# A change to a kernel

A Trainium2 kernel in raw Bass. Each change is traced through the code before it is run; then its result is given, and at the end why.

## The inputs

From the reference program:

~~~python
D_MODEL = 2048
BATCH = 1
SEQ = 256
DEPTH = 1
CHUNK = 64
Q_BLOCK = 128
MLA_HEADS = 16
QK_NOPE = 128
QK_ROPE = 64
V_HEAD = D_MODEL // MLA_HEADS
Q_LORA = 512
KV_LORA = 256
ROPE_THETA = 10000.0
CONV_CH = 1024
CONV_WIDTH = 31
MEM_LEN = 256
MEM_HEADS = 4
MEM_HEAD_DIM = D_MODEL // MEM_HEADS
D_FF = ((-(-8 * D_MODEL // 3)) + 255) // 256 * 256
N_IN = Q_LORA + KV_LORA + QK_ROPE + 2 * CONV_CH + 2 * D_MODEL
EPS = 1e-6
NEG_INF = -1e30
kernel_name = "hybrid_mla_conformer_gated_block"
_drawn_inputs = setup_inputs
def setup_inputs(seed: int = 0) -> dict:
    key = jax.random.key(seed)
    ks = jax.random.split(key, 32)
    f32 = jnp.float32
    L = DEPTH
    def w(k, shape, fan_in):
        return jax.random.normal(k, shape, f32) * (fan_in ** -0.5)
    def gain(k, shape):
        return 1.0 + 0.02 * jax.random.normal(k, shape, f32)
    def bias(k, shape):
        return 0.02 * jax.random.normal(k, shape, f32)
    x = jax.random.normal(ks[0], (BATCH, SEQ, D_MODEL), f32)
    mem = jax.random.normal(ks[1], (BATCH, MEM_LEN, D_MODEL), f32)
    offset = jax.random.randint(ks[2], (BATCH, 1), 0, 4096, dtype=jnp.int32)
    positions = (offset + jnp.arange(SEQ, dtype=jnp.int32)[None, :]).astype(jnp.int32)
    return {
        "x": x,
        "mem": mem,
        "positions": positions,
        "norm_mix": gain(ks[3], (L, D_MODEL)),
        "w_in": w(ks[4], (L, D_MODEL, N_IN), D_MODEL),
        "b_conv_in": bias(ks[5], (L, 2 * CONV_CH)),
        "norm_cq": gain(ks[6], (L, Q_LORA)),
        "w_uq": w(ks[7], (L, Q_LORA, MLA_HEADS * (QK_NOPE + QK_ROPE)), Q_LORA),
        "norm_ckv": gain(ks[8], (L, KV_LORA)),
        "w_ukv": w(ks[9], (L, KV_LORA, MLA_HEADS * (QK_NOPE + V_HEAD)), KV_LORA),
        "w_dw": w(ks[10], (L, CONV_WIDTH, CONV_CH), CONV_WIDTH),
        "b_dw": bias(ks[11], (L, CONV_CH)),
        "ln_conv_g": gain(ks[12], (L, CONV_CH)),
        "ln_conv_b": bias(ks[13], (L, CONV_CH)),
        "w_pw2": w(ks[14], (L, CONV_CH, D_MODEL), CONV_CH),
        "b_pw2": bias(ks[15], (L, D_MODEL)),
        "w_o": w(ks[16], (L, D_MODEL, D_MODEL), D_MODEL),
        "norm_cross": gain(ks[17], (L, D_MODEL)),
        "norm_mem": gain(ks[18], (L, D_MODEL)),
        "w_q_mem": w(ks[19], (L, D_MODEL, D_MODEL), D_MODEL),
        "w_kv_mem": w(ks[20], (L, D_MODEL, 2 * D_MODEL), D_MODEL),
        "w_o_mem": w(ks[21], (L, D_MODEL, D_MODEL), D_MODEL),
        "norm_ffn": gain(ks[22], (L, D_MODEL)),
        "w_gate": w(ks[23], (L, D_MODEL, D_FF), D_MODEL),
        "w_up": w(ks[24], (L, D_MODEL, D_FF), D_MODEL),
        "w_down": w(ks[25], (L, D_FF, D_MODEL), D_FF),
        "norm_final": gain(ks[26], (D_MODEL,)),
    }
def setup_inputs(seed=0):
    import zlib
    import numpy as np
    out = dict(_drawn_inputs(seed))
    spreads = {}
    factors = {'norm_mix': 6.791,
     'b_conv_in': 7.061,
     'norm_cq': 8.0,
     'norm_ckv': 8.0,
     'b_dw': 3.741,
     'ln_conv_g': 6.968,
     'ln_conv_b': 7.746,
     'b_pw2': 4.701,
     'norm_cross': 8.0,
     'norm_mem': 8.0,
     'norm_ffn': 4.021,
     'norm_final': 2.896}
    for name, (base, spread) in spreads.items():
        noise = np.random.default_rng([zlib.crc32(name.encode()), seed]).standard_normal(out[name].shape)
        drawn = base * np.exp(spread * noise) if base else spread * noise
        out[name] = __import__('jax').numpy.asarray(drawn.astype(out[name].dtype))
    for name, factor in factors.items():
        out[name] = (out[name] * factor).astype(out[name].dtype)
    return out
~~~

## The kernel

This version passes the check below. Parts that the changes do not touch are left out, as marked.

~~~python
import math
from contextlib import ExitStack
import numpy as np
import concourse.bass as bass
from concourse import mybir
F32 = mybir.dt.float32
F32R = mybir.dt.float32r
I32 = mybir.dt.int32
ACT = mybir.ActivationFunctionType
ALU = mybir.AluOpType
AX = mybir.AxisListType
ds = bass.ds
P = 128
TOK = 256
NB = TOK // P
D = 2048
DK = D // P
CH = 512
Q_LORA, KV_LORA, ROPE, NOPE, VH = 512, 256, 64, 128, 128
# ... lines 20 to 27 left out
MEM_SCALE = float(D // MEM_HEADS) ** -0.5
# ... lines 29 to 32 left out
TW = 1024
# ... lines 34 to 36 left out
COL_G = COL_U + 2 * CONV_CH
T_A, T_B, T_C = 0, 16, 48
T_E, T_D, T_F = 144, 208, 224
T_G, T_H, T_I, T_J = 256, 288, 320, 496
# ... lines 41 to 48 stand in the diff
VECS = [("norm_mix", 16), ("norm_cross", 16), ("norm_mem", 16), ("norm_ffn", 16),
        ("b_conv_in", 16), ("norm_cq", 4), ("norm_ckv", 2), ("b_dw", 8), ("ln_conv_g", 8), ("ln_conv_b", 8)]
ROW, _n = {}, 0
for _name, _rows in VECS:
# ... lines 53 to 55 left out
def program(nc, x, memT, positions, vecs, w_in, w_uq, w_ukv, w_dwT, w_pw2, b_pw2, w_o, w_q_mem, w_kv_mem,
# ... lines 57 to 64 left out
    with ctx:
        def sb(stack, name, shape, dt=F32):
            return stack.enter_context(nc.sbuf_tensor(name, shape, dt))
        def sem(name):
            return ctx.enter_context(nc.semaphore(name))
# ... lines 70 to 77 left out
        row_bc = sb(row_age, "row_bc", [P, D])
# ... lines 79 to 87 left out
        turns = sb(ctx, "turns", [P, 2, NB, 32])
# ... lines 89 to 102 left out
        xs = sb(ctx, "xs", [P, NB, D])
# ... lines 104 to 113 left out
        gates = sb(early, "gates", [P, NB, 2 * D])
# ... lines 115 to 135 left out
        crossT = [sb(later, f"crossT{j}", [P, DK, TOK], F32R) for j in range(2)]
        middle = ExitStack()
        oT = [sb(middle, f"oT{j}", [P, DK, TOK], F32R) for j in range(2)]
        memV = sb(middle, "memV", [P, NB, D])
# ... lines 140 to 144 left out
        x_f = [sb(middle, "x_f", [P, 4, TOK])[:, :, :], row_bc[:, 0:4 * TOK].rearrange("p (k t) -> p k t", t=TOK)]
# ... lines 146 to 167 left out
        turned = sem("turned")
# ... lines 169 to 202 left out
        m_scores, m_max0, m_max, m_exp, m_inv = (sem(n) for n in
            ("m_scores", "m_max0", "m_max", "m_exp", "m_inv"))
        m_norm, m_turned, m_out, m_pv, o_hi, o_done = (sem(n) for n in
# ... lines 206 to 211 stand in the diff
            ("silu_done", "act_turned", "act_hi_out", "act_lo_out"))
        x_done = sem("x_done")
        table_loaded = sem("table_loaded")
# ... lines 215 to 217 left out
        def vcol(name, k):
            return vecT[:, ds(k + ROW[name], 1)] if not isinstance(k, int) else \
                vecT[:, ROW[name] + k:ROW[name] + k + 1]
        def cols(start, n):
            return slice(start, start + n) if isinstance(start, int) else ds(start, n)
# ... lines 223 to 230 left out
        def _(sp):
            def tile(base, t, src, kt, n, ahead=0):
# ... lines 233 to 235 left out
                dst = raw[:, s, 0:kt * n].rearrange("p (k n) -> p k n", k=kt)
                sp.dma_start(dst, src).then_inc(raw_full[s], 16)
            def x_piece(lo, hi, done):
                sp.dma_start(xs[:, :, lo:hi], x_v[:, :, lo:hi]).then_inc(done, 16)
# ... lines 240 to 265 left out
            for n_chunks, col0, first in ((3, D, T_E), (4, 0, T_E + 24)):
# ... lines 267 to 270 left out
            for t in range(8):
                tile(T_E + 56, t, wkv_v[:, 2 * t:2 * t + 2, D + 3 * CH:2 * D], 2, CH)
            for w_v, n_chunks, n_tiles, first in ((wpw_v, 4, 4, T_D), (wo_v, 4, 8, T_F),
                                                  (wq_v, 4, 8, T_G), (wom_v, 4, 8, T_H)):
# ... lines 275 to 288 left out
            for b in range(NB):
                for c, ready, n in ((2, y_right, 1), (0, y_left, 1), (3, y_right, 2)):
                    at = slice(c * CH, (c + 1) * CH)
                    sp.wait_ge(ready, 2 * b + n)
                    sp.dma_start(out_v[:, b, at], xs[:, b, at]).then_inc(y_out, 16)
            sp.wait_ge(y_out, 128)
        @block.tensor
        def _(pe):
# ... lines 297 to 318 left out
            def turn_group(q, bank, blocks):
# ... lines 320 to 323 left out
                ins.then_inc(turned, 1)
            def turn_stage(q, fills):
                pe.wait_ge(stage_full, fills)
                for g in range(2):
                    turn_group(q, g, [stage[:, b, (2 * g + k) * P:(2 * g + k + 1) * P]
                                      for k in range(2) for b in range(NB)])
            def operand_ready(q):
                pe.wait_ge(turned_out[0], q + 1)
                pe.wait_ge(turned_out[1], q + 1)
# ... lines 333 to 479 left out
            def kv_products(base, chunk):
                pe.wait_ge(lo_done, base + 12)
                pe.wait_ge(acc_free[0], chunk)
                for h in range(2):
                    o = acc[:, 0, h * TOK:(h + 1) * TOK]
                    at = slice(h * (NOPE + VH), h * (NOPE + VH) + NOPE)
# ... lines 486 to 566 left out
            def pointwise(c, first):
                for t in range(4):
# ... lines 569 to 571 left out
                    if t == 2 and not first:
                        turn_stage(c + (Q_D - 1), 2 * c + 2 * S_D)
            pointwise(0, True)
            with pe.Fori(1, 4) as c:
                pointwise(c, False)
# ... lines 577 to 587 stand in the diff
                products(T_F, t, 8, mixT, 2 * t, 2, CH, C_F)
                if t == 2:
                    turn_stage(Q_D + 3, 2 * (S_D + 4))
            with pe.Fori(1, 4) as c:
                x_update(c, T_F, C_F, mixT)
            def mem_queries(h):
                turn_stage(Q_G + h - 2, 2 * (S_G + h + 1))
            def mem_scores(h):
                if h < 2:
                    pe.wait_ge(mq_lo, h + 1)
                else:
                    operand_ready(Q_G + h - 2)
# ... lines 600 to 619 left out
            def mem_values(h):
# ... lines 621 to 624 left out
                for g, bank in enumerate((ov, xt)):
                    for m in range(2):
                        for kb in range(2):
                            o = bank[:, m * TOK:(m + 1) * TOK]
                            at = slice((2 * g + m) * P, (2 * g + m + 1) * P)
                            mm(o, val_h[1][:, kb, at], probs_mT[0][:, kb, :], start=kb == 0, stop=False)
                            mm(o, val_h[0][:, kb, at], probs_mT[1][:, kb, :], start=False, stop=False)
# ... lines 632 to 641 stand in the diff
                    if c == 3 and t == 0:
                        mem_queries(2)
                    if c > 1 and t == 1:
                        mem_scores(c - 2)
# ... lines 646 to 653 left out
            for t in range(8):
                if t % 2 == 0:
                    pe.wait_ge(o_done, t + 2)
                products(T_H, t, 8, oT, 2 * t, 2, CH, C_H)
# ... lines 658 to 663 left out
                    mem_probs_turn(3)
                if t == 4:
                    mem_values(3)
# ... lines 667 to 676 stand in the diff
                for t in range(8):
                    products(i * 16 + T_I, t, 8, crossT, 2 * t, 2, CH, 2 * i + C_I)
                for t in range(8):
                    products(i * 16 + (T_I + 8), t, 8, crossT, 2 * t, 2, CH, 2 * i + (C_I + 1))
# ... lines 681 to 687 left out
            def last_tiles(base):
                for b, half in ((0, None), (1, 0), (1, 1)):
                    n = CH if half is None else CH // 2
                    o = acc[:, b, :] if half is None else tp[:, half, 0:n]
                    for t in range(20, 24):
# ... lines 693 to 696 left out
                        for k in range(kt):
                            hi, lo = (actT[j][:, k0 + k, b * P:(b + 1) * P] for j in range(2))
                            at = k * CH + (half or 0) * n
                            whi, wlo = w_hi[:, s, at:at + n], w_lo[:, s, at:at + n]
# ... lines 701 to 716 left out
        def _(act):
# ... lines 718 to 729 left out
            def turned_hi_part(g, count, dst, gain=None, scale=1.0):
                act.wait_ge(turned, count)
                if gain is None:
                    fn(dst[0].rearrange("p k t -> p (k t)"), tp[:, g, :], ACT.Copy, scale=scale)\
                        .then_inc(turned_hi, 1)
                else:
                    for k in range(2):
                        ins = fn(dst[k], tp[:, g, k * TOK:(k + 1) * TOK], ACT.Copy, scale=gain[k])
                    ins.then_inc(turned_hi, 1)
            def sum_squares(n, norm, b, c, src, scale=None):
# ... lines 740 to 742 left out
                fn(junk[:, 0:src.shape[-1]], src, ACT.Square,
                   accum_out=sq[:, norm, b, cols(c, 1)], **kw).then_inc(square_sum, 1)
# ... lines 745 to 756 left out
            def x_hi(g, name, count):
                turned_hi_part(g % 2, count, [mixT[0][:, 2 * g + k, :] for k in range(2)],
                               gain=[vcol(name, 2 * g + k) for k in range(2)])
# ... lines 760 to 786 left out
            for t in range(8):
# ... lines 788 to 791 left out
                if t == 2:
                    for g in range(2):
                        turned_hi_part(g, 2 * Q_CQ + g + 1, [cqT[0][:, 2 * g + k, :] for k in range(2)],
                                       gain=[vcol("norm_cq", 2 * g + k) for k in range(2)])
                if t == 7:
                    act.wait_ge(turned, 2 * Q_CQ + 2)
# ... lines 798 to 806 left out
            def sigmoid_turned(c, q):
                for g in range(2):
                    act.wait_ge(turned, 2 * q + g + 1)
# ... lines 810 to 814 left out
            for c in range(4):
                for t in range(8):
                    if t == 7:
                        if c == 0:
                            act.wait_ge(turned, 2 * Q_CKV + 2)
# ... lines 820 to 829 left out
                    if c == 0 and t == 5:
                        turned_hi_part(0, 2 * Q_CKV + 1, [ckvT[0][:, k, :] for k in range(2)],
                                       gain=[vcol("norm_ckv", k) for k in range(2)])
                    if c == 0 and t == 5:
                        act.wait_ge(turned, 2 * Q_CKV + 2)
# ... lines 835 to 848 left out
            def queries_out(p, q, first):
                act.wait_ge(turned, 2 * q + 1)
# ... lines 851 to 853 left out
                act.wait_ge(turned, 2 * q + 2)
                fn(qrT[:, :], tp[:, 1, 0:TOK], ACT.Copy).then_inc(turned_out[1], 1)
            def rotary_out(p, q, first):
                if not first:
                    act.wait_ge(scores_ready, 2 * p)
                for b in range(NB):
                    act.wait_ge(turned, 2 * q + (b + 1))
# ... lines 861 to 883 left out
            def operand_hi(g):
                dst, k0 = mem_rows(g)
# ... lines 886 to 888 left out
            def gate_and_pair(i, nth, parity=0, last=False):
                first = nth == 0
                for t in range(12):
# ... lines 892 to 908 left out
                    if t == 10:
# ... lines 910 to 913 left out
                        for b, dst in enumerate((knT[:, :, :].rearrange("p h t -> p (h t)"),
                                                 v_pair[parity][:, :, :, :].rearrange("p b h d -> p (b h d)"))):
                            acc_full(b, i * 3 + (C_C + 2), i * 12 + (T_C + 12))
                            fn(dst, acc[:, b, :], ACT.Copy).then_inc(kv_ready, 1)
# ... lines 918 to 939 left out
            def to_stage(chunk, last_tile, fills, read, before, norm):
                act.wait_ge(read, before)
                for b in range(NB):
                    acc_full(b, chunk, last_tile)
                    fn(stage[:, b, :], acc[:, b, :], ACT.Copy, scale=rfac[:, norm, b:b + 1]).then_inc(stage_full, 1)
                    act.wait_ge(stage_full, fills + (b + 1))
                    act.sem_inc(acc_free[b], 1)
            def keys_out(c, chunk, last_tile):
                for b in range(NB):
                    acc_full(b, chunk, last_tile)
                    fn(xs[:, b, cols(c * CH, CH)], acc[:, b, :], ACT.Copy, scale=rfac[:, R_MEM, b:b + 1])\
# ... lines 951 to 953 left out
            def values_out(c, chunk, last_tile):
                for b in range(NB):
                    acc_full(b, chunk, last_tile)
                    fn(memV[:, b, cols(c * CH, CH)], acc[:, b, :], ACT.Copy, scale=rfac[:, R_MEM, b:b + 1])\
# ... lines 958 to 984 left out
            for t in range(8):
# ... lines 986 to 990 left out
                if t == 5:
                    for j in range(CT):
# ... lines 993 to 995 left out
                        ins = fn(conv[:, j, :], bank[:, (j % 2) * TOK:(j % 2 + 1) * TOK], ACT.Silu,
                                 scale=vcol("ln_conv_g", j), bias=vcol("ln_conv_b", j)).then_inc(silu_ready, 1)
# ... lines 998 to 1009 left out
            def merged_hi(c, q, count):
                for g in range(2):
                    turned_hi_part(g, count + (g + 1), [mixT[0][:, cols(c * 4 + 2 * g, 2), :]], scale=0.5)
            def pointwise(c, first):
                for t in range(4):
                    split_hi(c * 4 + T_D, t + 4)
                    if t == 2 and not first:
                        merged_hi(c - 1, None, 2 * c + (2 * Q_D - 2))
# ... lines 1018 to 1028 stand in the diff
                    sum_squares(z + b, norm, b, c, stage[:, b, :])
            def x_part_hi(c, done, gain):
                act.wait_ge(x_turned, done + 1)
                for k in range(4):
                    ins = fn(x_f[done % 2][:, k, :], x_f[done % 2][:, k, :], ACT.Copy, scale=vcol(gain, c * 4 + k))
                ins.then_inc(x_gained, 1)
                act.wait_ge(x_gained, done + 1)
                fn(crossT[0][:, cols(c * 4, 4), :], x_f[done % 2], ACT.Copy).then_inc(x_hi_out, 1)
            def x_update(c, tile0, done, s0, z0, norm, gain):
                for t in range(8):
                    split_hi(c * 8 + tile0, t + 4)
                    if t == 6:
                        x_part_hi(c - 1, c + (done - 1), gain)
                    if t == 7:
                        x_squares(c, 2 * c + 2 * s0, 2 * c + z0, norm)
            for t in range(8):
                split_hi(T_F, t + 4)
                if t == 2:
                    merged_hi(3, None, 2 * (Q_D + 3))
                if t == 7:
                    x_squares(0, 2 * S_F, Z_F, R_CROSS)
            for c in range(1, 4):
                x_update(c, T_F, 0, S_F, Z_F, R_CROSS, "norm_cross")
            def mem_queries_hi(h):
                if h > 0:
                    act.wait_ge(m_scores, h)
                if h < 2:
                    act.wait_ge(mq_turned, h + 1)
                    fn(memqT[0][:, :, :], x_f[0], ACT.Copy).then_inc(mq_hi, 1)
                else:
                    for g in range(2):
                        turned_hi_part(g, 2 * (Q_G + h - 2) + (g + 1), [memqT[0][:, 2 * g:2 * g + 2, :]])
# ... lines 1061 to 1083 left out
                if h > 0:
                    act.wait_ge(m_pv, 2 * h)
                fn(val_h[0][:, :, :], memV[:, :, h * CH:(h + 1) * CH], ACT.Copy).then_inc(val_hi, 1)
            for t in range(8):
# ... lines 1088 to 1101 stand in the diff
                        to_stage(c + C_G, c * 8 + (T_G + 8), 2 * c + 2 * S_G,
                                 *((mq_turned, c) if c < 3 else (turned, 2 * (Q_G + 1))), R_CROSS)
                    split_hi(c * 8 + T_G, t + 4)
                    if c == 3 and t == 1:
# ... lines 1106 to 1125 left out
            for t in range(8):
                if t == 0:
                    mem_probs_hi(2)
                split_hi(T_H, t + 4)
# ... lines 1130 to 1136 left out
                if t == 3:
                    mem_probs_hi(3)
                if t == 4:
                    mem_out_hi(3)
# ... lines 1141 to 1147 stand in the diff
                for b in range(NB):
                    acc_full(b, chunk, last_tile)
                    fn(silu_g[:, b, :], acc[:, b, :], ACT.Silu, scale=rfac[:, R_FFN, b:b + 1])\
                        .then_inc(silu_done, 1)
                    act.wait_ge(silu_done, 2 * n + (b + 1))
                    act.sem_inc(acc_free[b], 1)
            def act_hi(n):
                act.wait_ge(act_turned, n + 1)
                fn(actT[0][:, cols(n * 4, 4), :], act_f[:, :, :], ACT.Copy).then_inc(act_hi_out, 1)
# ... lines 1157 to 1167 stand in the diff
                        silu_out(2 * i + C_I, i * 16 + (T_I + 8), i)
                    split_hi(i * 16 + T_I, t + 4)
                    if t == 9:
                        act_hi(i - 1)
            def down(c, first, end):
# ... lines 1173 to 1177 left out
                for b in range(NB) if not end else ():
                    act.wait_ge(x_done, 2 * c + (b + 1))
                    sum_squares(2 * c + (Z_J + b), R_FIN, b, c, xs[:, b, cols(c * CH, CH)], scale=D ** -0.5)
# ... lines 1181 to 1184 left out
            for b in range(NB):
                act.wait_ge(x_done, 7 + b)
                if b == 0:
                    sum_squares(6 + Z_J, R_FIN, 0, 3, xs[:, 0, 3 * CH:], scale=D ** -0.5)
                else:
                    act.wait_ge(square_sum, 7 + Z_J)
                    fn(junk[:, 0:CH // 2], xs[:, 1, 3 * CH:3 * CH + CH // 2], ACT.Square, scale=D ** -0.5,
                       accum_out=sq_half[:, :]).then_inc(square_sum, 1)
                    act.wait_ge(x_done, 9)
                    sum_squares(8 + Z_J, R_FIN, 1, 3, xs[:, 1, 3 * CH + CH // 2:], scale=D ** -0.5)
                act.wait_ge(gained, 3)
                act.wait_ge(r_final, b + 1)
                for c in range(2):
                    at = slice(c * CH, (c + 1) * CH)
                    fn(xs[:, b, at], xs[:, b, at], ACT.Copy, scale=rfac[:, R_FIN, b:b + 1]).then_inc(y_left, 1)
# ... lines 1200 to 1202 left out
        def _(dve):
            V = nc.vector
            def split_lo(base, t, width=TW):
                s = t % RING
                dve.wait_ge(hi_done, base + (t + 1))
                V.tensor_tensor(w_lo[:, s, 0:width], raw[:, s, 0:width], w_hi[:, s, 0:width].bitcast(F32),
                                ALU.subtract).then_inc(lo_done, 1)
# ... lines 1210 to 1214 left out
            def turned_lo_part(g, count, dst, gain=None, scale=1.0):
                dve.wait_ge(turned_hi, count)
                if gain is None:
                    V.scalar_tensor_tensor(out=dst[1][0].rearrange("p k t -> p (k t)"), in0=tp[:, g, :], scalar=scale,
                                           in1=dst[0][0].rearrange("p k t -> p (k t)").bitcast(F32),
                                           op0=ALU.mult, op1=ALU.subtract).then_inc(turned_out[g], 1)
                else:
                    for k in range(2):
                        ins = V.scalar_tensor_tensor(out=dst[1][k], in0=tp[:, g, k * TOK:(k + 1) * TOK],
                                                     scalar=gain[k], in1=dst[0][k].bitcast(F32),
                                                     op0=ALU.mult, op1=ALU.subtract)
                    ins.then_inc(turned_out[g], 1)
            sums = [0]
            def mean_square(norm, n, parts, count):
                dve.wait_ge(square_sum, count)
                if parts > 1:
                    V.tensor_reduce(ssum[:, norm, :], sq[:, norm, :, 0:parts], AX.X, ALU.add).then_inc(sums_step, 1)
                    sums[0] += 1
                    dve.wait_ge(sums_step, sums[0])
                    src = ssum[:, norm, :]
                else:
                    src = sq[:, norm, :, 0:1].rearrange("p b o -> p (b o)")
                V.tensor_scalar(mean_sq[:, norm, :], src, 1.0 / n, EPS, ALU.mult, ALU.add).then_inc(ms_ready, 1)
            dve.wait_ge(vec_in, 16)
            def x_lo(g, name, count):
                turned_lo_part(g % 2, count, [[mixT[j][:, 2 * g + k, :] for k in range(2)] for j in range(2)],
                               gain=[vcol(name, 2 * g + k) for k in range(2)])
            x_lo(0, "norm_mix", 1)
            for done, ready, half in ((hi_head, lo_head, slice(0, CH)), (hi_done, lo_done, slice(CH, TW))):
                dve.wait_ge(done, 1)
                V.tensor_tensor(w_lo[:, 0, half], raw[:, 0, half], w_hi[:, 0, half].bitcast(F32),
                                ALU.subtract).then_inc(ready, 1)
# ... lines 1247 to 1249 left out
            for t in range(16):
# ... lines 1251 to 1264 left out
                if t == 10:
                    for g in range(2):
                        turned_lo_part(g, H_CQ + g + 1, [[cqT[j][:, 2 * g + k, :] for k in range(2)] for j in range(2)],
                                       gain=[vcol("norm_cq", 2 * g + k) for k in range(2)])
# ... lines 1269 to 1301 left out
            for c in range(4):
                for t in range(8):
# ... lines 1304 to 1306 left out
                    if c == 0 and t == 5:
                        turned_lo_part(0, H_CKV + 1, [[ckvT[j][:, k, :] for k in range(2)] for j in range(2)],
                                       gain=[vcol("norm_ckv", k) for k in range(2)])
# ... lines 1310 to 1318 left out
            def taps(j, w0, w1, before, turns=()):
                turns = list(turns)
# ... lines 1321 to 1378 left out
            def operand_lo(g):
                dst, k0 = mem_rows(g)
# ... lines 1381 to 1394 left out
            def gate_and_pair(i, nth, last=False):
                first = nth == 0
                for t in range(12):
# ... lines 1398 to 1420 left out
                    at = share_first if first else share_last if last else share
                    turns = range(*(0, 0) if (last if t > 9 else first) else (turn_next if t > 9 else turn_now).get(t, (0, 0)))
# ... lines 1423 to 1460 left out
            with dve.Fori(2, 4) as c:
                for t in range(8):
                    split_lo(c * 8 + T_E, t + 4)
                    late_taps(c, t)
            for t in range(8):
                split_lo(T_E + 32, t + 4)
# ... lines 1467 to 1481 left out
            for t in range(8):
                split_lo(T_E + 40, t + 4)
                if t in (1, 2):
# ... lines 1485 to 1487 left out
                    for h in range(2):
                        V.tensor_scalar(ln_tok[:, b, h * CH:(h + 1) * CH], banks[b][h], bn2[:, b, 0:1],
                                        rfac[:, R_LN, b:b + 1], ALU.subtract, ALU.mult).then_inc(ln_ready, 1)
                key_turns((14, 16, 16, 16, 18, 20, 22, 24)[t], (16, 16, 16, 18, 20, 22, 24, 26)[t])
            for t in range(8):
                split_lo(T_E + 48, t + 4)
                if t in (1, 3):
                    g = t // 2
                    dve.wait_ge(convT_hi, g + 1)
                    V.tensor_tensor(convT[1][:, 4 * g:4 * g + 4, :], conv[:, 4 * g:4 * g + 4, :],
                                    convT[0][:, 4 * g:4 * g + 4, :].bitcast(F32), ALU.subtract).then_inc(convT_lo, 1)
                key_turns((26, 29, 29, 31, 31, 34, 36, 39)[t], (29, 29, 31, 31, 34, 36, 39, 41)[t])
            for t in range(8):
                split_lo(T_E + 56, t + 4)
                key_turns((41, 43, 46, 48, 51, 53, 56, 58)[t], (43, 46, 48, 51, 53, 56, 58, 60)[t])
            def bias_added(b, c, chunk, last_tile, free):
                if free is not None:
                    dve.wait_ge(turned, free)
                acc_full(b, chunk, last_tile)
                V.tensor_tensor(stage[:, b, :], acc[:, b, :], row_bc[:, cols(c * CH, CH)], ALU.add)\
                    .then_inc(acc_free[b], 1)
            def merge(c, chunk, before):
                for b in range(NB):
                    dve.wait_ge(acc_free[b], chunk + 1)
                    V.scalar_tensor_tensor(out=stage[:, b, :], in0=gates[:, b, cols(c * CH + D, CH)], scalar=1.0,
                                           in1=stage[:, b, :], op0=ALU.add, op1=ALU.mult).then_inc(pw_step, 1)
                for b in range(NB):
                    dve.wait_ge(pw_step, before + (b + 1))
                    V.tensor_tensor(stage[:, b, :], stage[:, b, :], gates[:, b, cols(c * CH, CH)], ALU.add)\
                        .then_inc(stage_full, 1)
            def merged_lo(c, count):
                for g in range(2):
                    turned_lo_part(g, count + (g + 1),
                                   [[mixT[j][:, cols(c * 4 + 2 * g, 2), :]] for j in range(2)], scale=0.5)
            dve.wait_ge(branch_a, PAIRS)
            def pointwise(c, first, free):
                for t in range(4):
# ... lines 1525 to 1528 left out
                    split_lo(c * 4 + T_D, t + 4)
# ... lines 1530 to 1532 left out
                        key_turns(60 + t, 61 + t)
                if not first:
                    merged_lo(c - 1, 2 * c + (H_D - 2))
                merge(c, c + C_D, 2 * c)
# ... lines 1537 to 1559 stand in the diff
                    dve.wait_ge(turned, free)
                if turns is not None:
                    dve.wait_ge(x_turned, turns)
                if copied is not None:
                    dve.wait_ge(x_new, copied)
                    dve.wait_ge(square_sum, squared)
                acc_full(b, chunk, last_tile)
                V.tensor_tensor(stage[:, b, :], acc[:, b, :], xs[:, b, cols(c * CH, CH)], ALU.add)\
                    .then_inc(stage_full, 1)
                dve.wait_ge(stage_full, fills + (b + 1))
                dve.sem_inc(acc_free[b], 1)
            dve.wait_ge(x_back, 64)
            for t in range(8):
                for b in range(NB) if t == 6 else ():
                    new_x(b, 0, C_F, T_F + 8, 2 * S_F, 2 * (Q_D + 4))
                split_lo(T_F, t + 4)
                if t == 2:
                    merged_lo(3, H_D + 6)
            for c in range(1, 4):
                for t in range(8):
                    for b in range(NB) if t == 6 else ():
                        new_x(b, c, c + C_F, c * 8 + (T_F + 8), 2 * c + 2 * S_F, turns=c,
# ... lines 1582 to 1587 stand in the diff
                    dve.wait_ge(x_lo_out, 3)
                    if h > 0:
                        dve.wait_ge(mq_lo, h)
                at = (0, 4, 8, 12, 16, 16, 16, 16, 16) if h == 0 else (0, 4, 8, 10, 13, 16, 16, 16, 16)
                for n in range(at[t], at[t + 1]):
                    i, j = n // 4, n % 4
                    src = stage[32 * i:32 * i + 32, :, :].rearrange("p b (k c) -> p b k c", c=P)
                    dst = x_f[0][32 * j:32 * j + 32, :, :].rearrange("p k (b t) -> p b k t", b=NB)
                    ins = V.transpose(dst[:, :, :, 32 * i:32 * i + 32], src[:, :, :, 32 * j:32 * j + 32])
                if at[t] < 16 and at[t + 1] == 16:
                    ins.then_inc(mq_turned, 1)
            def mem_queries_lo(h):
                if h < 2:
                    dve.wait_ge(mq_hi, h + 1)
                    V.tensor_tensor(memqT[1][:, :, :], x_f[0], memqT[0][:, :, :].bitcast(F32), ALU.subtract)\
                        .then_inc(mq_lo, 1)
                else:
                    dve.wait_ge(m_scores, h)
                    for g in range(2):
                        turned_lo_part(g, 2 * (h - 2) + (H_G + g + 1), [[memqT[j][:, 2 * g:2 * g + 2, :]] for j in range(2)])
# ... lines 1608 to 1622 left out
            def mem_probs_lo(h):
                dve.wait_ge(m_out_hi, h + 1)
                hi, lo = (probs_mT[j][:, :, :].rearrange("p k t -> p (k t)") for j in range(2))
                V.tensor_tensor(lo, sc[:, 1, :], hi.bitcast(F32), ALU.subtract).then_inc(m_out, 1)
            def mem_out_lo(h):
                for g, bank in enumerate((ov, xt)):
                    dve.wait_ge(o_hi, 2 * h + (g + 1))
                    hi, lo = (oT[j][:, h * 4 + 2 * g:h * 4 + 2 * g + 2, :].rearrange("p k t -> p (k t)") for j in range(2))
                    V.tensor_tensor(lo, bank[:, :], hi.bitcast(F32), ALU.subtract).then_inc(o_done, 1)
            def keys_lo(h):
                dve.wait_ge(key_hi, h + 1)
                V.tensor_tensor(key_h[1][:, :, :], memKT[:, h * 4:h * 4 + 4, :], key_h[0][:, :, :].bitcast(F32),
                                ALU.subtract).then_inc(key_lo, 1)
            def values_lo(h):
                dve.wait_ge(val_hi, h + 1)
# ... lines 1638 to 1652 stand in the diff
                    if c == 3 and t == 1:
                        mem_max(1)
                        mem_queries_lo(2)
                    if c == 2 and t == 1:
# ... lines 1657 to 1678 left out
            for t in range(8):
                for b in range(NB) if t == 6 else ():
                    new_x(b, 0, C_H, T_H + 8, 2 * S_H, 2 * (Q_G + 2))
# ... lines 1682 to 1686 left out
                split_lo(T_H, t + 4)
# ... lines 1688 to 1694 left out
                    mem_probs_lo(3)
                if t == 4:
                    mem_out_lo(3)
# ... lines 1698 to 1710 stand in the diff
                                       in1=silu_g[:, b, :], op0=ALU.mult, op1=ALU.mult).then_inc(stage_full, 1)
                dve.wait_ge(stage_full, 2 * n + (2 * S_I + b + 1))
                dve.sem_inc(acc_free[b], 1)
            def act_turn(t, n):
                if t == 0:
                    dve.wait_ge(stage_full, 2 * n + (2 * S_I + 2))
                if t < 8:
                    for i, j in ((2 * t // 4, 2 * t % 4), ((2 * t + 1) // 4, (2 * t + 1) % 4)):
                        src = stage[32 * i:32 * i + 32, :, :].rearrange("p b (k c) -> p b k c", c=P)
                        dst = act_f[32 * j:32 * j + 32, :, :].rearrange("p k (b t) -> p b k t", b=NB)
                        ins = V.transpose(dst[:, :, :, 32 * i:32 * i + 32], src[:, :, :, 32 * j:32 * j + 32])
                    if t == 7:
                        ins.then_inc(act_turned, 1)
                if t == 10:
                    dve.wait_ge(act_hi_out, n + 1)
# ... lines 1726 to 1741 stand in the diff
                        gated_up(b, i, 2 * i + (C_I + 1), i * 16 + (T_I + 16))
                    split_lo(i * 16 + T_I, t + 4)
                    act_turn(t, i - 1)
            def down(c, first, end):
                for t in range(24):
                    for b in range(NB) if t == 22 and not end else ():
                        acc_full(b, c + C_J, c * 24 + (T_J + 24))
                        V.tensor_tensor(xs[:, b, cols(c * CH, CH)], acc[:, b, :], xs[:, b, cols(c * CH, CH)],
# ... lines 1750 to 1752 left out
                    if t + 4 < 24 or not end:
                        split_lo(c * 24 + T_J, t + 4, down_tile((t + 4) % 24)[1] * CH)
# ... lines 1755 to 1769 left out
            def last_rows(b, at, new):
                V.tensor_tensor(xs[:, b, at], new, xs[:, b, at], ALU.add).then_inc(x_done, 1)
# ... lines 1772 to 1800 left out
        def _(gp):
# ... lines 1802 to 1812 left out
            def step(ins):
# ... lines 1814 to 1836 left out
            for part in (c2, c3):
                step(G.tensor_scalar(trig[:, :, :, :], turns[:, :, :, :], part, None, ALU.mult))
                step(G.tensor_tensor(resid[:, :, :, :], resid[:, :, :, :], trig[:, :, :, :], ALU.subtract))
            step(G.tensor_scalar(resid[:, 1, :, :], resid[:, 1, :, :], math.pi / 2, None, ALU.add))
# ... lines 1841 to 1850 left out
            def row_factor(norm):
                gp.wait_ge(ms_ready, norm + 1)
                G.tensor_tensor(rfac[:, norm, :], mean_sq[:, norm, :], minus_half[:, :], ALU.pow).then_inc(r_ready, 1)
            def rope(src, dst, heads, wait, before, done):
# ... lines 1855 to 1863 left out
                G.tensor_tensor(dst[0], a1, b1, ALU.subtract)
                return G.tensor_tensor(dst[1], a2, b2, ALU.add)
            row_factor(R_X)
            row_factor(R_CQ)
            gp.wait_ge(turned, 8)
# ... lines 1869 to 1889 left out
            gp.wait_ge(turned, 2 * Q_CKV + 2)
            def query_rope(p, first):
                gp.wait_ge(q_ready, 2 * p + 2)
                if not first:
                    gp.wait_ge(turned, 2 * p + 2 * Q_C)
# ... lines 1895 to 1908 left out
            gp.dma_start(row_bc[:, :], b_pw2.broadcast_to([P, D])).then_inc(row_in, 16)
            x_again(3)
            def keep_x(c, fills):
                at = gp.snap(c * CH) if not isinstance(c, int) else c * CH
                gp.wait_ge(stage_full, fills)
                G.tensor_copy(xs[:, :, cols(at, CH)], stage[:, :, :]).then_inc(x_new, 1)
            def x_part_lo(c, done):
# ... lines 1916 to 1922 stand in the diff
                    keep_x(c, 2 * c + (2 * first_fill + 2))
                row_factor(norm)
            gp.wait_ge(act_lo_out, D_FF // CH)
            gp.dma_start(row_bc[:, :], norm_final.rearrange("(o n) -> o n", o=1).broadcast_to([P, D]))\
                .then_inc(gain_in, 16)
            gp.wait_ge(gain_in, 16)
            for c in range(3):
                gp.wait_ge(square_sum, Z_J + 2 * c + 2)
                at = slice(c * CH, (c + 1) * CH)
                G.tensor_tensor(xs[:, :, at], xs[:, :, at], row_bc[:, None, at].broadcast_to([P, NB, CH]),
# ... lines 1933 to 1941 left out
def kernel(**inputs):
# ... lines 1943 to 1956 left out
    args.append(nc.dram_tensor("out_0_dram", (1, TOK, D), F32, kind="ExternalOutput").ap())
# ... lines 1958 to 1960 left out
~~~

## The check

Each version is built for the chip and then run in the instruction-level simulator with its race detector on. The run must end, and the outputs must be finite and agree with the reference within bounds. A version can fail by a data race, a semaphore race, a deadlock, NaN or inf, wrong values, a read of memory that it has not written, or a refusal by the build. The simulator fills memory that was never written with NaN and refuses most reads of bytes that still belong to an earlier tile.

## Change 1, to the kernel above

~~~diff
--- before.py
+++ after.py
@@ -41,8 +41,8 @@
 T_END = 592
 C_A, C_B, C_C, C_E, C_D, C_F, C_G, C_H, C_I, C_J = 0, 2, 6, 30, 38, 42, 46, 50, 54, 76
 Q_X, Q_CQ, Q_CKV, Q_B, Q_C, Q_LAST = 0, 4, 5, 6, 7, 14
-Q_D, Q_F, Q_G, Q_H = 15, 19, 20, 22
-H_X, H_CQ, H_CKV, H_D, H_F, H_G, H_H = 0, 8, 10, 11, 19, 21, 25
+Q_D, Q_G = 15, 19
+H_X, H_CQ, H_CKV, H_D, H_G = 0, 8, 10, 11, 19
 S_A, S_B, S_D, S_F, S_G, S_H, S_I = 0, 2, 6, 10, 14, 18, 22
 Z_X, Z_CQ, Z_CKV, Z_F, Z_H, Z_J = 0, 8, 10, 12, 20, 28
 R_X, R_CQ, R_CKV, R_MEM, R_LN, R_CROSS, R_FFN, R_FIN = range(8)
@@ -206,6 +206,7 @@
             ("m_norm", "m_turned", "m_out", "m_pv", "o_hi", "o_done"))
         key_hi, key_lo, val_hi, val_lo, m_out_hi = (sem(n) for n in
             ("key_hi", "key_lo", "val_hi", "val_lo", "m_out_hi"))
+        last_x_out = sem("last_x_out")
         x_new, x_turned, x_gained, x_hi_out, x_lo_out = (sem(n) for n in
             ("x_new", "x_turned", "x_gained", "x_hi_out", "x_lo_out"))
         silu_done, act_turned, act_hi_out, act_lo_out = (sem(n) for n in
@@ -577,11 +578,11 @@
             def x_update(c, tile0, chunk0, lhs):
                 for t in range(8):
                     products(c * 8 + tile0, t, 8, lhs, 2 * t, 2, CH, c + chunk0)
-            def x_operand(t, done, q):
+            def x_operand(t, done):
                 if t in (0, 2, 4):
                     pe.wait_ge(x_lo_out, done + t // 2 + 1)
                 if t == 6:
-                    operand_ready(q)
+                    pe.wait_ge(last_x_out, done // 3 + 1)
             for t in range(8):
                 if t % 2 == 0:
                     operand_ready(Q_D + t // 2)
@@ -632,10 +633,8 @@
                             ins = mm(o, val_h[0][:, kb, at], probs_mT[0][:, kb, :], start=False, stop=kb == 1)
                     ins.then_inc(m_pv, 1)
             for t in range(8):
-                x_operand(t, 0, Q_F)
+                x_operand(t, 0)
                 products(T_G, t, 8, crossT, 2 * t, 2, CH, C_G)
-                if t == 1:
-                    turn_stage(Q_F, 2 * (S_F + 4))
             for c in range(1, 4):
                 for t in range(8):
                     products(c * 8 + T_G, t, 8, crossT, 2 * t, 2, CH, c + C_G)
@@ -667,10 +666,8 @@
             with pe.Fori(1, 4) as c:
                 x_update(c, T_H, C_H, oT)
             for t in range(8):
-                x_operand(t, 3, Q_H)
+                x_operand(t, 3)
                 products(T_I, t, 8, crossT, 2 * t, 2, CH, C_I)
-                if t == 1:
-                    turn_stage(Q_H, 2 * (S_H + 4))
             for t in range(8):
                 products(T_I + 8, t, 8, crossT, 2 * t, 2, CH, C_I + 1)
             with pe.Fori(1, D_FF // CH) as i:
@@ -1018,11 +1015,6 @@
             pointwise(0, True)
             with act.Fori(1, 4) as c:
                 pointwise(c, False)
-            def new_x_hi(c, dst, gain, count):
-                for g in range(2):
-                    turned_hi_part(g, count + (g + 1), [dst[0][:, cols(c * 4 + (2 * g + k), 1), :]
-                                                       .rearrange("p o t -> p (o t)") for k in range(2)],
-                                   gain=[vcol(gain, c * 4 + (2 * g + k)) for k in range(2)])
             def x_squares(c, fills, z, norm):
                 for b in range(NB):
                     act.wait_ge(stage_full, fills + (b + 1))
@@ -1088,14 +1080,15 @@
                 if t == 7:
                     act.wait_ge(x_new, 4)
                     act.wait_ge(r_ready, R_CROSS + 1)
-                    to_stage(C_G, T_G + 8, 2 * S_G, turned, 2 * (Q_F + 1), R_CROSS)
+                    to_stage(C_G, T_G + 8, 2 * S_G, x_turned, 4, R_CROSS)
                 split_hi(T_G, t + 4)
-                if t == 5:
+                if t == 2:
+                    x_part_hi(3, 3, "norm_cross")
+                if t == 6:
+                    act.wait_ge(last_x_out, 1)
                     keys_hi(0)
-                if t == 6:
+                if t == 7:
                     values_hi(0)
-                if t == 1:
-                    new_x_hi(3, crossT, "norm_cross", 2 * Q_F)
             for c in range(1, 4):
                 for t in range(8):
                     if t == 7:
@@ -1141,7 +1134,7 @@
                 if t == 7:
                     x_squares(0, 2 * S_H, Z_H, R_FFN)
             for c in range(1, 4):
-                x_update(c, T_H, 3, S_H, Z_H, R_FFN, "norm_ffn")
+                x_update(c, T_H, 4, S_H, Z_H, R_FFN, "norm_ffn")
             def silu_out(chunk, last_tile, n):
                 if not (isinstance(n, int) and n == 0):
                     act.wait_ge(stage_full, 2 * n + 2 * S_I)
@@ -1157,11 +1150,13 @@
             for t in range(16):
                 if t == 7:
                     act.wait_ge(r_ready, R_FFN + 1)
+                    act.wait_ge(last_x_out, 2)
                     silu_out(C_I, T_I + 8, 0)
                 split_hi(T_I, t + 4)
                 if t == 1:
-                    new_x_hi(3, crossT, "norm_ffn", 2 * Q_H)
                     load_table(ACT.Silu)
+                if t == 2:
+                    x_part_hi(3, 7, "norm_ffn")
             with act.Fori(1, D_FF // CH) as i:
                 for t in range(16):
                     if t == 7:
@@ -1537,23 +1532,27 @@
             pointwise(0, True, None)
             with dve.Fori(1, 4) as c:
                 pointwise(c, False, 2 * c + 2 * Q_D)
-            def new_x_lo(c, gain, count):
-                for g in range(2):
-                    turned_lo_part(g, count + (g + 1),
-                                   [[crossT[j][:, cols(c * 4 + (2 * g + k), 1), :].rearrange("p o t -> p (o t)")
-                                     for k in range(2)] for j in range(2)],
-                                   gain=[vcol(gain, c * 4 + (2 * g + k)) for k in range(2)])
-            def x_turn(t, done, fills):
+            def last_x_lo(done):
+                dve.wait_ge(x_hi_out, done + 1)
+                V.tensor_tensor(crossT[1][:, 12:16, :], x_f[done % 2], crossT[0][:, 12:16, :].bitcast(F32),
+                                ALU.subtract).then_inc(last_x_out, 1)
+            def last_x_turn(step, done, fills):
+                x_turn(step, done, fills, at=(0, 6, 11, 16))
+            def x_turn(t, done, fills, at=(0, 3, 6, 9, 12, 14, 16, 16, 16)):
                 if t == 0:
                     dve.wait_ge(stage_full, fills)
-                    if done >= 2:
+                    if done in (2, 3):
                         dve.wait_ge(x_lo_out, done - 1)
-                for n in range((0, 3, 6, 9, 12, 14, 16, 16)[t], (3, 6, 9, 12, 14, 16, 16, 16)[t]):
+                    if done >= 4:
+                        dve.wait_ge(last_x_out, 1)
+                    if done >= 6:
+                        dve.wait_ge(x_lo_out, done - 2)
+                for n in range(at[t], at[t + 1]):
                     i, j = n // 4, n % 4
                     src = stage[32 * i:32 * i + 32, :, :].rearrange("p b (k c) -> p b k c", c=P)
                     dst = x_f[done % 2][32 * j:32 * j + 32, :, :].rearrange("p k (b t) -> p b k t", b=NB)
                     ins = V.transpose(dst[:, :, :, 32 * i:32 * i + 32], src[:, :, :, 32 * j:32 * j + 32])
-                if t == 5:
+                if at[t] < 16 and at[t + 1] == 16:
                     ins.then_inc(x_turned, 1)
             def new_x(b, c, chunk, last_tile, fills, free=None, turns=None, copied=None, squared=None):
                 if free is not None:
@@ -1582,6 +1581,8 @@
                               copied=c, squared=2 * c + Z_F)
                     split_lo(c * 8 + T_F, t + 4)
                     x_turn(t, c - 1, 2 * c + 2 * S_F)
+                    if c == 3 and t > 5:
+                        last_x_turn(t - 6, 3, 2 * S_F + 8)
             def mem_query_turns(t, h):
                 if t == 0:
                     dve.wait_ge(stage_full, 2 * (S_G + h + 1))
@@ -1638,15 +1639,16 @@
                 V.tensor_tensor(val_h[1][:, :, :], memV[:, :, h * CH:(h + 1) * CH], val_h[0][:, :, :].bitcast(F32),
                                 ALU.subtract).then_inc(val_lo, 1)
             for t in range(8):
+                split_lo(T_G, t + 4)
                 if t == 0:
+                    last_x_turn(2, 3, 2 * S_F + 8)
+                if t == 1:
                     mean_square(R_CROSS, D, 4, Z_F + 8)
-                split_lo(T_G, t + 4)
-                if t == 5:
+                    last_x_lo(3)
+                if t == 6:
                     keys_lo(0)
-                if t == 6:
+                if t == 7:
                     values_lo(0)
-                if t == 1:
-                    new_x_lo(3, "norm_cross", H_F)
             for c in range(1, 4):
                 for t in range(8):
                     split_lo(c * 8 + T_G, t + 4)
@@ -1698,13 +1700,15 @@
             for c in range(1, 4):
                 for t in range(8):
                     for b in range(NB) if t == 6 else ():
-                        new_x(b, c, c + C_H, c * 8 + (T_H + 8), 2 * c + 2 * S_H, turns=c + 3,
+                        new_x(b, c, c + C_H, c * 8 + (T_H + 8), 2 * c + 2 * S_H, turns=c + 4,
                               copied=c + 4, squared=2 * c + Z_H)
                     split_lo(c * 8 + T_H, t + 4)
-                    x_turn(t, c + 2, 2 * c + 2 * S_H)
+                    x_turn(t, c + 3, 2 * c + 2 * S_H)
+                    if c == 3 and t > 5:
+                        last_x_turn(t - 6, 7, 2 * S_H + 8)
             def gated_up(b, n, chunk, last_tile):
                 if isinstance(n, int) and n == 0:
-                    dve.wait_ge(turned, 2 * (Q_H + 1))
+                    dve.wait_ge(x_turned, 8)
                 dve.wait_ge(silu_done, 2 * n + (b + 1))
                 acc_full(b, chunk, last_tile)
                 V.scalar_tensor_tensor(out=stage[:, b, :], in0=acc[:, b, :], scalar=rfac[:, R_FFN, b:b + 1],
@@ -1726,16 +1730,17 @@
                     V.tensor_tensor(actT[1][:, cols(n * 4, 4), :], act_f[:, :, :],
                                     actT[0][:, cols(n * 4, 4), :].bitcast(F32), ALU.subtract).then_inc(act_lo_out, 1)
             for t in range(16):
-                if t == 0:
-                    mean_square(R_FFN, D, 4, Z_H + 8)
                 if t == 14:
                     dve.wait_ge(x_new, 8)
                     dve.wait_ge(r_ready, R_FFN + 1)
                 for b in range(NB) if t == 14 else ():
                     gated_up(b, 0, C_I + 1, T_I + 16)
                 split_lo(T_I, t + 4)
+                if t == 0:
+                    last_x_turn(2, 7, 2 * S_H + 8)
                 if t == 1:
-                    new_x_lo(3, "norm_ffn", H_H)
+                    mean_square(R_FFN, D, 4, Z_H + 8)
+                    last_x_lo(7)
             with dve.Fori(1, D_FF // CH) as i:
                 for t in range(16):
                     for b in range(NB) if t == 14 else ():
@@ -1916,7 +1921,7 @@
                 gp.wait_ge(x_hi_out, done + 1)
                 hi, lo = (crossT[j][:, cols(c * 4, 4), :] for j in range(2))
                 G.tensor_tensor(lo, x_f[done % 2], hi.bitcast(F32), ALU.subtract).then_inc(x_lo_out, 1)
-            for first_fill, norm, done in ((S_F, R_CROSS, 0), (S_H, R_FFN, 3)):
+            for first_fill, norm, done in ((S_F, R_CROSS, 0), (S_H, R_FFN, 4)):
                 keep_x(0, 2 * first_fill + 2)
                 for c in range(1, 4):
                     x_part_lo(c - 1, c + (done - 1))
~~~

### Trace

1. The hunks, in order.
- Constants: Q_F, Q_H, H_F, H_H go; Q_G becomes 19, H_G becomes 19.
- New semaphore `last_x_out`.
- PE: `x_operand` loses `q`, and its t == 6 wait moves to `last_x_out`. Both `turn_stage` calls (bank `tp`) go.
- ACT: `new_x_hi` goes. `x_part_hi(3, 3)` and `x_part_hi(3, 7)` arrive. `to_stage(C_G…)` waits on `x_turned` 4. `keys_hi(0)`/`values_hi(0)` move to t = 6/7. Phase H uses `done` base 4. `silu_out` is preceded by a `last_x_out` wait.
- DVE: `new_x_lo` goes, `last_x_lo` and `last_x_turn` arrive, `x_turn` takes a table `at`, `mean_square` moves to t = 1, and `keys_lo`/`values_lo` move.
- GpSimd: phase H `done` base is 4.

2. Renumbering of `turned`. Q_D covers 15..18, so PE has incremented `turned` 38 times before the memory queries. With Q_G = 19, `turned_hi_part(g, 2 * (Q_G + h - 2) + (g + 1)` waits for 39 and 40 at h = 2, which are the next two increments. `to_stage` at c = 3 waits for 2*(19+1) = 40, which is query 2 turned. `new_x(b, 0, C_H, …, 2 * (Q_G + 2))` waits for 42, reached by query 3. `turned_hi` is H_D + 8 = 19 before query 2, and `mem_queries_lo(2)` waits for H_G + 1 = 20 and 21. `operand_ready(Q_G + h - 2)` waits for `turned_out` 20 and 21, one per stage per bank, and the removed stages were one each. The counts agree.

3. The table in `x_turn`. The default (0,3,6,9,12,14,16,16,16) does 3,3,3,3,2,2 transposes for t = 0..5. At t = 5, `at[t] < 16 and at[t + 1] == 16` is 14 and 16, so `x_turned` rises once; t = 6, 7 give none, and `at[8]` exists. The last part uses (0,6,11,16): steps 0, 1, 2 do 6, 5, 5, and only step 2 increments. All sixteen 32×32 blocks are covered once.

4. `x_turned` and partners by `done`. Phase F: dones 0, 1, 2 in c = 1..3, then done 3, giving `x_turned` 4. Phase H: `x_turn(t, c + 3, …)` gives dones 4, 5, 6, then 7, total 8. ACT: `x_update(c, T_H, 4…)` calls `x_part_hi(c - 1, c + 3)`, dones 4, 5, 6, waiting `x_turned` 5, 6, 7. `x_gained` and `x_hi_out` stand at 4 after phase F, so `x_gained` waits 5, 6, 7 match. GpSimd: `x_part_lo(c - 1, c + 3)` waits `x_hi_out` 5, 6, 7. `x_f[done % 2]` has the same parity on all three engines. `new_x(… turns=c + 4)` waits 5, 6, 7, the turn of the chunk then in `stage`.

5. `x_lo_out` now skips dones 3 and 7. It is 3 after phase F and 6 after phase H. PE `x_operand(t, 0)` waits 1, 2, 3 and `x_operand(t, 3)` waits 4, 5, 6. `done // 3 + 1` gives `last_x_out` 1 and 2. All are reachable and none is met early.

6. Is an `x_f` buffer overwritten while read?
- Done 2 (`x_f[0]`) waits `x_lo_out` 1. Done 3 (`x_f[1]`) waits 2, the end of done 1's GpSimd read, itself after ACT's copy.
- Done 4 (`x_f[0]`) follows the memory queries, not a cross part. The last readers are ACT in `mem_queries_hi(1)` and DVE in `mem_queries_lo(1)`. `mq_lo` 2 gates PE's `mem_scores(1)`, and DVE's `mem_queries_lo(2)` waits `m_scores` 2, so both reads are finished long before T_H c = 1.
- Done 5 (`x_f[1]`) waits `last_x_out` 1, the end of done 3's read. Done 6 waits `x_lo_out` 4 (done 4) and done 7 waits 5 (done 5), by `done - 2`.
The question closes on those waits.

7. `x_f[1]` lies in `row_bc[:, 0:4 * TOK]` and is now live into T_G. Could key or value operands share that space? Their allocations are left out. ACT waits `last_x_out` 1 before `keys_hi(0)`, and `values_hi(0)` follows it on ACT; `keys_lo(0)` waits `key_hi`, hence follows too. The `norm_final` load into `row_bc` waits for all of `act_lo_out`, which descends through PE from `last_x_out` 2.

8. `stage` hand-over. `last_x_turn(0, 3, 2 * S_F + 8)` waits `stage_full` 28; at c = 3, t = 6 `new_x` has just raised it to 6 + 20 + 2 = 28. The next writer is ACT's `to_stage(C_G…)`: it waits `x_turned` 4 (DVE turns), `x_new` 4 (GpSimd copy), and ACT's own squares carried `square_sum`, which fed `r_ready`. In phase H the fill count is 6 + 36 + 2 = 44 = 2*S_H + 8. The next writer, `gated_up(0)`, waits `x_turned` 8 and `x_new` 8; the squares are covered by `mean_square(R_FFN, D, 4, Z_H + 8)` at t = 1, before t = 14.

9. Is there a cycle at the start of T_G? DVE at t = 1 blocks in `last_x_lo(3)` for `x_hi_out` 4, which ACT gives at t = 2 after `split_hi(T_G, 6)`. Taking a four-slot ring (the RING line is left out), tile 6 needs PE past tile 2 and raw slot 2 released. Tiles 0..3 were split by DVE in T_F's tail, tiles 4 and 5 at t = 0, 1. PE tile 2 needs only `x_lo_out` 2. ACT then waits `x_turned` 4, given by DVE at t = 0. So ACT arrives, DVE resumes, and PE tile 6 finds `last_x_out` 1. `mean_square` before `last_x_lo` needs squares made at T_F's t = 7, already past. No cycle.

10. Later in T_G: DVE t = 6 waits `key_hi` 1 in `keys_lo(0)`; ACT t = 6 needs tile 10's slot, which PE tile 6 frees after DVE's split of tile 6 at t = 2, and `last_x_out` 1, given by DVE at t = 1. At t = 7 ACT needs `acc_full` for tile 8's count, `x_new` 4, and `r_ready` from `ms_ready` raised at t = 1. `values_lo(0)` at t = 7 follows `values_hi(0)`. The first PE use, `mem_scores(0)`, is at c = 2.

11. T_I repeats this. DVE t = 0 finishes done 7 and gives `x_turned` 8; ACT t = 2 consumes it; DVE t = 1 waits `x_hi_out` 8. PE tile 2 needs `x_lo_out` 5. ACT's `last_x_out` 2 wait at t = 7 is met by DVE t = 1. `load_table(ACT.Silu)` now precedes a Copy; the Trainium skill's ScalarE page says copy is filler in every table set, so the Copy result holds.

12. Operands and data. `last_x_lo` takes two SBUF inputs on partitions 0..127, shape [P, 4, TOK], and writes `crossT[1][:, 12:16, :]`, the slice PE reads at k 12..15, tiles 6 and 7. The gain is `vcol(gain, 12 + k)`, the same columns as before; the row factor is still applied after the product. `crossT` slots 12:16 in phase H were last read by T_G products, whose accumulators ACT drained before T_H. Removing PE's `tp` writes leaves no reader of them, since `new_x_hi` and `new_x_lo` are gone.

13. Remaining names: no printed line still uses Q_F, Q_H, H_F or H_H. One semaphore is added against the 256 on the core, of which some are reserved. Left-out lines bear on steps 7 and 9: the allocations and RING.

14. No fault was met. The riskiest access is the done 3 transpose into `x_f[1]` while the memory phase begins, closed by `x_lo_out` 2 before it and `last_x_out` 1 after it. Next is done 4 into `x_f[0]`, closed through `mq_lo` and `m_scores`. The forecast is that the version passes.

Verdict before the run: it passes the check (chance of passing: 90 in 100).

### Result

The version passed the check.

## Why change 1 passed

A near version failed with a semaphore race:

~~~text
SemaphoreRace: DVE (I-10984) increments semaphore 204:x_lo_out from 3 to 4 and is not ordered after PE (I-4278)'s wait for it >= 3, which can be met by Pool (I-11994) (incremented it to 3) and also by this update: on hardware the wait may pass after either.
~~~

From that version to this one:

~~~diff
--- before.py
+++ after.py
@@ -207,4 +207,5 @@
         key_hi, key_lo, val_hi, val_lo, m_out_hi = (sem(n) for n in
             ("key_hi", "key_lo", "val_hi", "val_lo", "m_out_hi"))
+        last_x_out = sem("last_x_out")
         x_new, x_turned, x_gained, x_hi_out, x_lo_out = (sem(n) for n in
             ("x_new", "x_turned", "x_gained", "x_hi_out", "x_lo_out"))
@@ -579,6 +580,8 @@
                     products(c * 8 + tile0, t, 8, lhs, 2 * t, 2, CH, c + chunk0)
             def x_operand(t, done):
-                if t % 2 == 0:
+                if t in (0, 2, 4):
                     pe.wait_ge(x_lo_out, done + t // 2 + 1)
+                if t == 6:
+                    pe.wait_ge(last_x_out, done // 3 + 1)
             for t in range(8):
                 if t % 2 == 0:
@@ -664,5 +667,5 @@
                 x_update(c, T_H, C_H, oT)
             for t in range(8):
-                x_operand(t, 4)
+                x_operand(t, 3)
                 products(T_I, t, 8, crossT, 2 * t, 2, CH, C_I)
             for t in range(8):
@@ -1083,5 +1086,5 @@
                     x_part_hi(3, 3, "norm_cross")
                 if t == 6:
-                    act.wait_ge(x_lo_out, 4)
+                    act.wait_ge(last_x_out, 1)
                     keys_hi(0)
                 if t == 7:
@@ -1148,5 +1151,5 @@
                 if t == 7:
                     act.wait_ge(r_ready, R_FFN + 1)
-                    act.wait_ge(x_lo_out, 8)
+                    act.wait_ge(last_x_out, 2)
                     silu_out(C_I, T_I + 8, 0)
                 split_hi(T_I, t + 4)
@@ -1533,5 +1536,5 @@
                 dve.wait_ge(x_hi_out, done + 1)
                 V.tensor_tensor(crossT[1][:, 12:16, :], x_f[done % 2], crossT[0][:, 12:16, :].bitcast(F32),
-                                ALU.subtract).then_inc(x_lo_out, 1)
+                                ALU.subtract).then_inc(last_x_out, 1)
             def last_x_turn(step, done, fills):
                 x_turn(step, done, fills, at=(0, 6, 11, 16))
@@ -1539,6 +1542,10 @@
                 if t == 0:
                     dve.wait_ge(stage_full, fills)
-                    if done >= 2:
+                    if done in (2, 3):
                         dve.wait_ge(x_lo_out, done - 1)
+                    if done >= 4:
+                        dve.wait_ge(last_x_out, 1)
+                    if done >= 6:
+                        dve.wait_ge(x_lo_out, done - 2)
                 for n in range(at[t], at[t + 1]):
                     i, j = n // 4, n % 4
~~~

The easiest place to break was the low part of the last chunk of x. DVE made it before the change too, in `new_x_lo`, but counted it on `turned_out`; it now comes from `x_f`, like the parts that Pool makes. Parts 0 to 2 are made by Pool, with `.then_inc(x_lo_out, 1)`. Part 3 is made by DVE, which here ends in `.then_inc(last_x_out, 1)`. PE matches this: `if t in (0, 2, 4):` waits on `x_lo_out`, and `if t == 6:` waits on `last_x_out`. Each semaphore has one incrementing engine, so its count names the finished part.

In the near version DVE incremented `x_lo_out` too, and PE waited on it at every even t. The message names the pair: Pool (I-11994) took it to 3, DVE (I-10984) from 3 to 4, and PE (I-4278) waits for 3, which either can meet. In the printed code DVE's `dve.wait_ge(x_hi_out, done + 1)` follows ACT only. Nothing printed orders Pool's third update or PE's wait before it. If DVE came first, two Pool updates plus DVE's would make 3, and PE could read low rows 8 to 11 of `crossT` before Pool wrote them (not run).

The rule behind the message: a wait must not be satisfiable by an increment that is ordered neither after it nor after the increments that it counted.

On a chip. No chip run of this version is shown, and a pass in the simulator leaves that open.

The trace in hindsight. The forecast was right. Step 5 decided it, by separating the counts: `x_lo_out` 3 and 6, `last_x_out` 1 and 2. It says "none is met early" but never asks which engines increment each semaphore, the point on which the near version failed.

Step 4 is false in "`x_gained` and `x_hi_out` stand at 4 after phase F". They stand at 3 after the T_F updates; `x_part_hi(3, 3, "norm_cross")`, in T_G at t == 2, makes them 4. The waits 5, 6, 7 still match.

The pass settles the cycle doubts of steps 9 to 11 and, for the simulator, the shared space of step 7. Steps 7 and 9 rested partly on left-out lines: the allocations and RING.

To carry over. When one part of a counted sequence is made by another engine, list every incrementer of its semaphore and check that no wait can be met by an update from that engine that is ordered neither after it nor after the updates that it counted; a separate semaphore with a matching wait closed this here.
